# A change to a kernel

A Trainium2 kernel in raw Bass. Each change is traced through the code before it is run; then its result is given, and at the end why.

## The inputs

From the reference program:

~~~python
D_MODEL = 1024
BATCH = 1
SEQ = 256
DEPTH = 2
CHUNK = 64
EPS = 1e-6
ROPE_BASE = 10000.0
RET_HEADS = 4
RET_DIM = 128
RET_VDIM = 128
ATT_HEADS = 8
ATT_DIM = 64
ATT_LEFT_CHUNKS = 8
REL_CLIP = 128
REL_SIZE = CHUNK - 1 + REL_CLIP + 1
SB_HEADS = 16
SB_DIM = 64
SB_BLOCK = 128
N_EXPERTS = 16
N_GROUPS = 4
TOP_K = 2
D_EXPERT = 512
N_EVEN = (DEPTH + 1) // 2
N_ODD = DEPTH // 2
RET_W = RET_HEADS * RET_DIM
RET_VW = RET_HEADS * RET_VDIM
ATT_W = ATT_HEADS * ATT_DIM
EVEN_IN = 2 * RET_W + 2 * RET_VW + 3 * ATT_W
EVEN_MIX = RET_VW + ATT_W
EVEN_SPLITS = (RET_W, 2 * RET_W, 2 * RET_W + RET_VW, 2 * RET_W + 2 * RET_VW,
               2 * RET_W + 2 * RET_VW + ATT_W, 2 * RET_W + 2 * RET_VW + 2 * ATT_W)
SB_W = SB_HEADS * SB_DIM
ODD_IN = 3 * SB_W
HEAD_DIM = 64
ROPE_DIM = HEAD_DIM // 4
ROPE_THETA = 500000.0
Q_BLOCK = 128
FOX_HEADS = D_MODEL // (2 * HEAD_DIM)
NSA_HEADS = D_MODEL // (2 * HEAD_DIM)
NSA_KV_GROUPS = 2
NSA_HPG = NSA_HEADS // NSA_KV_GROUPS
def setup_inputs(seed=0):
    out = dict(first_inputs(seed))
    for name, value in second_inputs(seed + 1).items():
        if name != "x":
            out[name + "_2"] = value
    return out
def setup_inputs(seed=0):
    import zlib
    import numpy as np
    out = dict(_drawn_inputs(seed))
    spreads = {}
    factors = {'att_q_norm_g': 8.0,
     'att_k_norm_g': 3.837,
     'ev_cmp_pos_k_2': 29.431,
     'ev_cmp_pos_v_2': 4.089,
     'od_lambda_2': 8.0,
     'od_subln_g_2': 64.0,
     'att_rel_bias': 3.241}
    for name, (base, spread) in spreads.items():
        noise = np.random.default_rng([zlib.crc32(name.encode()), seed]).standard_normal(out[name].shape)
        drawn = base * np.exp(spread * noise) if base else spread * noise
        out[name] = __import__('jax').numpy.asarray(drawn.astype(out[name].dtype))
    for name, factor in factors.items():
        out[name] = (out[name] * factor).astype(out[name].dtype)
    return out
~~~

## The kernel

This version passes the check below. Parts that the changes do not touch are left out, as marked.

~~~python
import concourse.bass as bass
from concourse import mybir
from contextlib import ExitStack
import numpy as np
F32 = mybir.dt.float32
F32R = mybir.dt.float32r
I32 = mybir.dt.int32
ALU = mybir.AluOpType
ACT = mybir.ActivationFunctionType
AX = mybir.AxisListType
S, D = 256, 1024
TB = S // 128
KD = D // 128
CHUNK = 64
RET_HEADS, RET_DIM = 4, 128
ATT_HEADS = 8
HD = 64
EXPERTS, GROUPS, PER_GROUP, D_EXP = 16, 4, 4, 512
D_FF = 2816
EVEN_IN, ODD_IN, EV_IN, OD_IN = 3584, 3072, 2848, 3072
# ... lines 21 to 26 left out
NEG = -1.0e30
# ... lines 28 to 30 left out
PASSES = GROUPS
# ... lines 32 to 37 left out
    def __init__(self, sem, at=0):
        self.sem, self.at, self.n = sem, at, 0
# ... lines 40 to 44 left out
class Plan:
# ... lines 46 to 67 left out
    def tiles_of(self, count, **kind):
        return [self.tile(**kind) for _ in range(count)]
# ... lines 70 to 81 left out
def make_plan():
# ... lines 83 to 92 left out
    def ada(count):
        for _ in range(count):
            kind = dict(user="pe", split=False) if len(st["ada"]) in ADA_ON_PE else dict(user="ada")
            st["ada"].append(p.tiles_of(2, **kind))
    def experts(l):
        st[f"moe{l}"] = p.tiles_of(PASSES * PASS_TILES)[0]
# ... lines 99 to 106 left out
    for l in range(2):
        p.turn(f"mem{l}", KD)
        st[f"kv{l}"] = []
        for _ in range(2):
# ... lines 111 to 113 left out
    for j in range(7):
        group("even_in", "act")
        ada(ADA_EVEN.count(j))
    ada(ADA_A0)
    proj("even_out", D, "dve")
# ... lines 119 to 127 left out
    proj("odd_out", D, "dve")
# ... lines 129 to 136 left out
    proj("ev_out", D, "dve")
# ... lines 138 to 142 left out
    proj("od_out", D, "dve")
# ... lines 144 to 146 left out
    return p, st
def build(nc, a, out):
    plan, st = make_plan()
# ... lines 150 to 157 stand in the diff
        HI = sb("weights_high", [128, SPLITS, TILE], F32R)
        LO = sb("weights_low", [128, SPLITS, TILE], F32R)
        PARTS = sb("features_parts", [128, 5120], F32R)
        X = sb("x_state", [128, TB, D])
        NB = sb("normed", [128, TB, D])
        PR = sb("projected", [128, TB * EVEN_IN])
        QK = sb("qk_features", [128, 16, S])
        AUX = sb("aux", [128, 3072])
        GB = sb("row_gains", [128, 3, D])
        MK = sb("mem_keys", [128, 2, 2, S])
        MV = sb("mem_values", [128, 2, TB, MEM_W])
        CS = sb("constants", [128, a["consts"].shape[1]])
# ... lines 170 to 173 left out
        CF = sb("c_features", [128, KD])
# ... lines 175 to 179 left out
        SCR = sb("scratch", [128, 8, 384])
        ST = sb("small", [128, 320])
        VAR = sb("variance", [128, 32])
        ROOT = sb("root", [128, 32])
        RSD = sb("reciprocal_root", [128, 32])
# ... lines 185 to 188 left out
        KEY = sb("slot_key", [128, TB])
# ... lines 190 to 202 left out
        before = CS[:, 128:256]
        strict = CS[:, 128:512]
        upto = CS[:, 512:640]
        after = CS[:, 640:768]
        iota = CS[:, 768:896]
# ... lines 208 to 218 left out
        MEM_HT = [HT, PR[:, 2048:4096].rearrange("p (k n) -> p k n", k=KD)]
        MEM_WEIGHTS = [x.rearrange("p (k n) -> p k n", k=KD)
                 for x in (AUX[:, 0:2048], SCR[:, :, :].rearrange("p a n -> p (a n)")[:, 0:2048], QK[:, 8:16, :].rearrange("p a b -> p (a b)"), PR[:, 5120:7168])]
# ... lines 222 to 224 left out
        HH, HL = [PARTS[:, 2048 * i:2048 * (i + 1)].rearrange("p (k n) -> p k n", k=KD) for i in range(2)]
        ACC = [GB[:, 2, 512 * i:512 * (i + 1)] for i in range(2)]
        FIRST_ACC = [PR[:, 4096:4608], PR[:, 4608:5120]]
        SCRF = SCR[:, :, :].rearrange("p a n -> p (a n)")
        PS = ctx.enter_context(nc.psum_tensor("banks", [128, 8, 512], F32))
        B = [PS[:, i, :] for i in range(8)]
# ... lines 231 to 234 left out
        def a0_squares(tb, j):
            at = EVEN_IN * tb + 1536
            return PR[:, at:at + 512] if j == 2 else SCRF[:, 1536 + 512 * tb:2048 + 512 * tb]
        def pview(n):
            return PR[:, 0:TB * n].rearrange("p (t n) -> p t n", t=TB)
# ... lines 240 to 252 left out
        turned = sem("transposed")
# ... lines 254 to 259 left out
        var_ready, root_ready, normed = sem("variance_ready"), sem("root_ready"), sem("normed")
# ... lines 261 to 283 left out
        plan_ready = sem("routing_ready")
        router_ready = sem("router_products")
        ffn_gate, ffn_up, ffn_silu, ffn_he = sem("ffn_gate"), sem("ffn_up"), sem("ffn_silu"), sem("ffn_hidden")
# ... lines 287 to 293 stand in the diff
        slots_chosen, gathered, backs_turned = sem("slots_chosen"), sem("tokens_gathered"), sem("backs_turned")
        xg_taken, xg_high, xg_split = sem("gathered_taken"), sem("gathered_high"), sem("gathered_split")
        backs_copied, keys_lowered = sem("backs_copied"), sem("keys_lowered")
        ovf = [{n: sem(f"over{l}_" + n) for n in NAMES} for l in range(2)]
# ... lines 298 to 300 left out
        SG = [QF[:, 1024 + 512 * i:1536 + 512 * i] for i in range(2)]
        HE = [QF[:, 2048 + 512 * i:2560 + 512 * i] for i in range(2)]
        HET = [QF[:, 3072 + 512 * i:3584 + 512 * i] for i in range(2)]
# ... lines 304 to 312 stand in the diff
        FHH, FHL = PARTS[:, 4096:4608], PARTS[:, 4608:5120]
        def slot(n):
            return W[:, n % RING, :]
# ... lines 316 to 329 left out
        PLACE = {x: i for i, x in enumerate(PASS_ORDER)}
# ... lines 331 to 342 left out
        TAIL = PR[:, TB * EV_IN:]
        CT, VC, VB, KC = TAIL[:, 0:256], TAIL[:, 256:384], TAIL[:, 384:896], TAIL[:, 896:926]
        KD4 = NB[:, :, 512:1024].rearrange("p t (x n) -> p t x n", x=4)
        XS = [NB[:, i, 0:496].rearrange("p (k n) -> p k n", k=16) for i in range(2)]
        CP = NB[:, 0, 512:768].rearrange("p (t n) -> p t n", t=TB)
        PCT = TAIL[:, 926:1182]
# ... lines 349 to 351 left out
        DIAG = PR[:, 6144:6400].rearrange("p (t n) -> p t n", t=TB)
        JUNK = [PR[:, 2048 + 512 * i:2560 + 512 * i] for i in range(4)]
        class Pairs:
            def __init__(self, name, P=None):
# ... lines 356 to 358 left out
                self.first, self.first_out, count, self.out_banks = {
# ... lines 360 to 364 left out
                self.items = [self.item(i, P) for i in range(count)]
            def item(self, i, P):
# ... lines 367 to 377 left out
                for e in range(2):
                    h, rows = 2 * p + e, slice(HD * e, HD * (e + 1))
                    own = slice(HD * e, HD * e + 8)
                    scores = []
                    for tb in range(TB):
                        here, n = slice(tb * 128, (tb + 1) * 128), self.keys[tb]
# ... lines 384 to 393 left out
                    if kind == "a0":
                        masks = [bias[:, h, 0:128], bias[:, h, 128:384]]
                        v = [P[:, jb, 3072 + HD * h:3072 + HD * (h + 1)] for jb in range(TB)]
# ... lines 397 to 399 left out
                    else:
                        masks = causal
                        at = 1024 + HD * h if kind == "fox" else (2440, 2696)[b] + HD * (h // 4)
                        v = [P[:, jb, at:at + HD] for jb in range(TB)]
# ... lines 404 to 407 left out
            def score_cols(self, tb):
                at = sum(self.keys[:tb])
                return slice(at, at + self.keys[tb])
# ... lines 411 to 413 left out
            def turned(self, t, e):
# ... lines 415 to 435 left out
        def _(eng):
# ... lines 437 to 483 left out
            def overflow(l):
# ... lines 485 to 488 left out
                with eng.If(over == 1):
                    eng.wait_ge(split_ready, 2 * (tiles[base + PASSES * PASS_TILES + SPLITS - 1]["split"] + 1))
                    for i, (kind, e) in enumerate(PASS_ORDER):
                        for half in range(2):
                            n = 2 * i + half
                            if n >= RING:
                                eng.wait_ge(ovf[l]["used"], n - RING + 1)
                            eng.dma_start(expert_slot(slot(n), kind), expert_source(l, kind, group, e, half))\
                                .then_inc(ovf_loaded[l][n % RING], 16)
                    eng.wait_ge(ovf[l]["used"], PASS_TILES)
# ... lines 499 to 565 left out
        def _(eng):
# ... lines 567 to 587 left out
            def features_wait(count=1):
# ... lines 589 to 612 left out
            def finish_chunk(mm, q):
                c = chunks[q]
                count = used if c["ready"][0] == "weights_used" else half
                mm.then_inc(*count.up())
# ... lines 617 to 640 left out
            def features_of_x(first=0):
                for tb in range(TB):
                    stay_busy(0, 0 if tb else 12)
                    normed_n[0] += 1
                    eng.wait_ge(normed, normed_n[0])
# ... lines 646 to 689 left out
            def modulate_a0(x):
# ... lines 691 to 696 left out
                for i, t in enumerate(st["ada"][j]):
# ... lines 698 to 705 left out
            def turn_normed(name, before=0, busy=()):
                stay_busy(0, before)
                normed_n[0] += 1
                eng.wait_ge(normed, normed_n[0])
                turn(name, lambda i, tb: NB[:, tb, i * 128:(i + 1) * 128], busy)
            def attention(pairs, between=lambda t: None, first=lambda t: None):
                n, u0, o0 = len(pairs.items), pairs.first, pairs.first_out
                nb = len(pairs.out_banks)
                for t in range(n + 2):
# ... lines 715 to 727 left out
                    if t >= 2:
# ... lines 729 to 737 left out
                        if joins and d["opens"]:
                            eng.matmul(o[:, 0:S], VB[:, 128 * d["p"]:128 * (d["p"] + 1)], PCT, start=True, stop=False,
                                       skip_group_check=True)
                        for jb in range(TB):
                            to = slice(128, 256) if jb and not pairs.wide else slice(0, 256)
                            for e in range(2):
                                part = pairs.turned(t - 2, e)[:, 256 * jb:256 * jb + to.stop - to.start]
# ... lines 745 to 762 left out
            def differences(P):
                for t in range(ATT_HEADS + 2):
                    if t < ATT_HEADS:
                        if t >= 2:
                            eng.wait_ge(diff_shifted, 4 * (t - 1))
                        for tb in range(TB):
                            n = 128 * (tb + 1)
                            for i in range(2):
                                rows = slice(HD * i, HD * (i + 1))
# ... lines 772 to 776 left out
                    if t >= 2:
# ... lines 778 to 782 left out
                        v = [P[:, jb, 2048 + 128 * h:2048 + 128 * (h + 1)] for jb in range(TB)]
# ... lines 784 to 794 left out
                                               diff_probs_at(h, 0)[:, i * 128:(i + 1) * 128], ident)
                        mm.then_inc(diff_turned, 1)
            def gather(G):
# ... lines 798 to 807 stand in the diff
                for tb in range(TB):
                    mm = eng.matmul(B[3][:, 256:260], SEL[:, tb, :], CMB[:, tb, :], start=(tb == 0), stop=(tb == TB - 1))
                mm.then_inc(backs_turned, 1)
            def experts_pass(m, P, G, wait_tile, exact):
# ... lines 812 to 819 left out
                def gate_or_up(b, e):
                    if e >= 2 and b == 0:
                        eng.wait_ge(m["hidden"], P * 4 + (e - 1))
# ... lines 823 to 828 left out
                def turn_hidden(e):
                    eng.wait_ge(m["hidden"], P * 4 + (e + 1))
                    if e >= 2:
                        eng.wait_ge(m["turned_split"], P * 4 + (e - 1))
# ... lines 833 to 837 left out
                    mm.then_inc(m["turned"], 1)
                def down(e, halves=(0, 1)):
                    eng.wait_ge(m["turned_split"], P * 4 + (e + 1))
# ... lines 841 to 854 left out
                for e in range(1, 4):
# ... lines 856 to 858 left out
                    if e < 3:
                        if e == 1 and not exact:
                            eng.wait_ge(m["y_taken"], P + 1)
                        down(e - 1)
                if not exact:
                    eng.wait_ge(m["hidden"], P * 4 + 3)
                    gather(G + 1)
                down(2, (0,))
# ... lines 867 to 879 stand in the diff
                    for k in range(KD):
                        mm = eng.matmul(B[6][:, tb * 16:(tb + 1) * 16], HT[:, k, tb * 128:(tb + 1) * 128], RW[:, k, :],
                                        start=(k == 0), stop=(k == KD - 1))
# ... lines 883 to 891 left out
                eng.matmul(B[7][:, 8:12], ones, hot[:, 0, :], start=True, stop=False)
                eng.matmul(B[7][:, 8:12], ones, hot[:, 1, :], start=False, stop=True).then_inc(router_ready, 1)
            def experts(l):
# ... lines 895 to 900 stand in the diff
                first_split = tiles[base]["split"]
                with eng.Fori(0, PASSES) as p:
                    def wait_tile(i):
                        eng.wait_ge(split_ready, p * 2 * PASS_TILES + 2 * (first_split + i + 1))
                        return high(first_split + i), low(first_split + i)
# ... lines 906 to 914 stand in the diff
                        eng.wait_ge(ovf_loaded[l][i % RING], 16 * (i // RING + 1))
# ... lines 916 to 923 stand in the diff
                    mm = eng.matmul(B[4 + q % 4][:, 0:256], left, right, start=i == 0, stop=i == len(steps) - 1)
                finish_chunk(mm, q)
            def mem_keys(l):
                qs, w = st[f"kv{l}"][0], MEM_WEIGHTS[2 * l + 0]
                eng.wait_ge(kv_loaded[2 * l + 0], 16)
                for i, q in enumerate(qs):
                    exact_chunk(q, [(w[:, k, i * 128:(i + 1) * 128], MEM_HT[l][:, k, :]) for k in range(KD)])
            def mem_values(l):
                qs, w = st[f"kv{l}"][1], MEM_WEIGHTS[2 * l + 1]
                eng.wait_ge(kv_loaded[2 * l + 1], 16)
                for tb, q in enumerate(qs):
# ... lines 935 to 939 left out
            turn("mem1", lambda i, tb: NB[:, tb, i * 128:(i + 1) * 128])
# ... lines 941 to 953 left out
            def turn_a0(x, at):
                if x >= 2:
                    eng.wait_ge(a0_taken, x - 1)
                for i in range(2):
                    for tb in range(TB):
                        dst = B[x % 2][:, i * S + tb * 128:i * S + (tb + 1) * 128]
# ... lines 960 to 1001 left out
            def in_a0(t):
# ... lines 1003 to 1005 left out
                if t == 1:
                    modulate_a0(4)
                    eng.wait_ge(a0_mixed, 1)
                    for k in range(RET_HEADS):
                        for tb in range(TB):
                            at = S * (k % 2) + 128 * tb
# ... lines 1012 to 1038 left out
            def stick_scores(t, stop):
# ... lines 1040 to 1042 left out
                for to, keys, asks in ((slice(0, 256), slice(0, 128), slice(0, 256)),
# ... lines 1044 to 1237 left out
        def _(eng):
# ... lines 1239 to 1259 left out
            def high_features(k, count, taken=None):
                if taken is not None:
                    for s in turn_taken:
                        eng.wait_ge(s, taken)
                eng.activation(HH[:, k:k + count, :], HT[:, k:k + count, :], ACT.Copy).then_inc(features_high, 1)
            def take_turned(name, dst, affine=None, split=False):
                first, items = turns[name]
                for i in range(items):
                    x = first + i
                    if x % 2 == 0:
                        eng.wait_ge(turned, x + 1)
                        if affine is None or affine(i) is None:
                            ins = eng.activation(dst(i), B[x % 4][:, 0:S], ACT.Copy)
                        else:
                            g, s = affine(i)
                            if s is None:
                                ins = eng.activation(dst(i), B[x % 4][:, 0:S], ACT.Copy, scale=g)
                            else:
                                ins = eng.activation(dst(i), B[x % 4][:, 0:S], ACT.Identity, scale=g, bias=s)
                        ins.then_inc(turn_taken[0], 1)
# ... lines 1280 to 1282 left out
            def take_features(count, gain=lambda k: 1.0, first=0):
                for k in range(count):
                    features[0] += 1
                    eng.wait_ge(feature_turned, features[0])
                    eng.activation(HH[:, k, :], B[first + k % 4][:, 0:S], ACT.Copy, scale=gain(k)).then_inc(features_high, 1)
            def take_chunks(qs, dst):
                for i, q in enumerate(qs):
                    c = chunks[q]
                    if c["evac"] == "act":
                        eng.wait_ge(by_name[c["ready"][0]], c["ready"][1])
                        o = dst(i)
                        eng.activation(o, B[4 + q % 4][:, 0:o.shape[-1]], ACT.Copy).then_inc(copied["act"], 1)
# ... lines 1295 to 1344 left out
            def norm_whole_x(done):
                warm(ACT.Sqrt)
                for tb in range(TB):
# ... lines 1348 to 1350 left out
                    eng.activation(ROOT[:, 2 + tb:3 + tb], SS[:, 4 + tb:5 + tb], ACT.Sqrt, scale=1.0 / D, bias=EPS_[:, :])\
# ... lines 1352 to 1354 left out
            def norm_project(name, done):
                qs = [(q, j, tb) for j, (_, pair_) in enumerate(st[name]) for tb, q in enumerate(pair_)]
                warm(ACT.Sqrt)
                for j, (ts, _) in enumerate(st[name]):
# ... lines 1359 to 1364 left out
            def attention(pairs, ahead=(), between=lambda t: None):
                n, u0, o0 = len(pairs.items), pairs.first, pairs.first_out
                for t in range(n + 2):
# ... lines 1368 to 1375 left out
                    if 1 <= t <= n:
# ... lines 1377 to 1380 left out
                        eng.activation(pairs.turned(t - 1, 0), B[4][:, 0:pairs.width], ACT.Copy)\
                           .then_inc(probs_copied[0], 1)
                    if t >= 2 and pairs.items[t - 2]["closes"]:
                        d = pairs.items[t - 2]
                        eng.wait_ge(values_ready, u0 + t - 1)
                        eng.activation(HH[:, d["k"], :], pairs.out_bank(d["out"])[:, 0:S], ACT.Copy).then_inc(out_high, 1)
# ... lines 1387 to 1389 left out
            def differences(ahead):
                n = ATT_HEADS
                for t in range(n + 3):
# ... lines 1393 to 1400 left out
                    if 1 <= t <= n:
# ... lines 1402 to 1405 left out
                        eng.activation(diff_turned_at(h), B[4 + h % 2][:, 0:384], ACT.Copy).then_inc(diff_copied, 1)
                    if t >= 3:
# ... lines 1408 to 1410 left out
                        for tb in range(TB):
                            eng.wait_ge(diff_out, 2 * h + tb + 1)
                            eng.activation(PR[:, 6144 + 128 * tb:6272 + 128 * tb], NB[:, tb, 128 * h:128 * (h + 1)], ACT.Square,
# ... lines 1414 to 1425 left out
            def high_gathered(G):
                eng.wait_ge(xg_taken, G * 8 + 8)
                eng.activation(XGH, XG, ACT.Copy).then_inc(xg_high, 1)
            def experts_pass(m, P, G, l, y, used_at, high_at, exact):
# ... lines 1430 to 1435 left out
                def silu(e):
                    eng.wait_ge(m["used"], used_at(2 * PLACE["g", e] + 1))
                    if e >= 2:
                        eng.wait_ge(m["hidden"], P * 4 + (e - 1))
                    eng.activation(SG[e % 2], B[4 + 2 * (e % 2)][:, :], ACT.Silu).then_inc(m["silu"], 1)
                def take_hidden(e):
                    eng.wait_ge(m["turned"], P * 4 + (e + 1))
# ... lines 1443 to 1445 left out
                    eng.activation(dst, B[2 + e % 2][:, :], ACT.Copy)\
                       .then_inc(m["turned_split" if exact else "turned_high"], 1)
                split_to(5)
                silu(0)
                split_to(8)
                silu(1)
# ... lines 1452 to 1454 left out
                silu(2)
# ... lines 1456 to 1458 left out
                silu(3)
# ... lines 1460 to 1467 left out
                split_to(25)
                if not exact:
                    high_gathered(G + 1)
# ... lines 1471 to 1479 stand in the diff
                splits(first["split"] + SPLITS)
                for half in range(2):
                    take_gathered(5 * l, l, half)
                high_gathered(5 * l)
                with eng.Fori(0, PASSES) as p:
                    def high_at(i):
                        t = tiles[first["n"] + i]
                        for x in range(2):
# ... lines 1488 to 1490 left out
                            eng.activation(half_of(high(t["split"]), x), half_of(slot(t["n"]), x), ACT.Copy)\
                               .then_inc(high_ready, 1)
                    experts_pass(moe, p + PASSES * l, p + 5 * l, l, p,
                                 lambda i: p * PASS_TILES + (first["order"] + i + 1), high_at, False)
                at_split[0] += PASSES * PASS_TILES
                over = eng.value_load(FLAG[0:1, 0:1], min_val=0, max_val=1)
                with eng.If(over == 1):
                    experts_pass(ovf[l], 0, 5 * l + 4, l, 0, lambda i: i + 1, None, True)
# ... lines 1499 to 1505 left out
            for tb in range(TB):
                square(NB[:, tb, :], PR[:, tb * D:(tb + 1) * D], tb)
            eng.wait_ge(squares, sq[0])
            take_root(SS, TB, D)
# ... lines 1510 to 1514 left out
            for tb in range(TB):
                square(PR[:, tb * D:(tb + 1) * D], X[:, tb, :], tb)
            eng.wait_ge(squares, sq[0])
            take_root(SS, TB, D)
# ... lines 1519 to 1526 left out
            def take_a0(x, gain=1.0):
                eng.wait_ge(a0_turned, x + 1)
                eng.activation(QK[:, 2 * x:2 * x + 2, :].rearrange("p k n -> p (k n)"), B[x % 2][:, :], ACT.Copy, scale=gain)\
                    .then_inc(a0_taken, 1)
            for j, (ts, qs) in enumerate(st["even_in"]):
# ... lines 1532 to 1535 left out
                for tb, q in enumerate(qs):
# ... lines 1537 to 1539 left out
                    eng.activation(P0[:, tb, at:at + 512], B[4 + q % 4][:, :], ACT.Silu if j == 6 else ACT.Copy)\
# ... lines 1541 to 1555 left out
            def in_a0(t):
                if t == 1:
                    for i in range(2):
                        features[0] += 2
                        eng.wait_ge(feature_turned, features[0])
                        eng.activation(HH[:, 2 * i:2 * i + 2, :].rearrange("p k n -> p (k n)"), B[2 + i][:, :], ACT.Copy)\
# ... lines 1562 to 1577 left out
            for t in range(STICKS + 3):
# ... lines 1579 to 1591 left out
                if 2 <= t < STICKS + 2:
                    eng.wait_ge(stick_valued, t - 1)
                    eng.activation(HH[:, t - 2, :], B[6][:, 0:S], ACT.Copy).then_inc(stick_high, 1)
# ... lines 1595 to 1605 left out
            for j, (ts, qs) in enumerate(st["ev_in"]):
                lo = 512 * EV_ORDER[j]
                splits(first_split + (4, 6, 8, 10, 11, 12)[j])
                if j == 4:
                    eng.wait_ge(gates_summed, 1)
                    eng.activation(CT, B[2][:, 0:S], ACT.Copy).then_inc(gates_copied, 1)
# ... lines 1612 to 1629 left out
            eng.activation(KC, B[2][:, 0:30], ACT.Copy).then_inc(*done.up())
            eng.activation(VC[0:CMP_N, :], B[3][0:CMP_N, 0:128], ACT.Copy).then_inc(cmp_act, 1)
# ... lines 1632 to 1647 left out
            def feed_forward(l):
# ... lines 1649 to 1651 left out
                def step(s, used_at, high_at, first=False):
                    for f in range(2):
# ... lines 1654 to 1659 left out
                        eng.activation(FSG[f], B[f][:, 0:S], ACT.Silu).then_inc(ffn_silu, 1)
# ... lines 1661 to 1663 left out
                def high_hidden():
                    eng.activation(FHH, FHE, ACT.Copy).then_inc(ffn_high, 1)
# ... lines 1666 to 1712 left out
        def _(eng):
            vec = Count(vec_done)
            V = eng.tensor_tensor
# ... lines 1716 to 1735 left out
            def low_features(k, count):
                parts[0] += 1
                eng.wait_ge(features_high, parts[0])
                V(HL[:, k:k + count, :], HT[:, k:k + count, :], HH[:, k:k + count, :].bitcast(F32), ALU.subtract).then_inc(features_split, 1)
            def take_turned(name, dst, affine=None, split=False):
                first, items = turns[name]
                for i in range(items):
# ... lines 1743 to 1745 left out
                    if x % 2 == 1:
                        eng.wait_ge(turned, x + 1)
                        if affine is None or affine(i) is None:
                            ins = eng.tensor_copy(dst(i), B[x % 4][:, 0:S])
                        else:
                            g, s = affine(i)
                            if s is None:
                                ins = eng.tensor_scalar(dst(i), B[x % 4][:, 0:S], g, None, ALU.mult)
                            else:
                                ins = eng.tensor_scalar(dst(i), B[x % 4][:, 0:S], g, s, ALU.mult, ALU.add)
                        ins.then_inc(turn_taken[1], 1)
# ... lines 1757 to 1764 left out
            def normalise(src):
                sqn[0] += TB
                root(TB)
                for tb in range(TB):
                    ins = eng.tensor_scalar(NB[:, tb, :], src(tb), RSD[:, tb:tb + 1], None, ALU.mult)
                ins.then_inc(normed, 1)
# ... lines 1771 to 1792 left out
            taken = copied["dve"]
            def low_parts(count, gain=None, first=0):
                for k in range(count):
                    parts[0] += 1
                    eng.wait_ge(features_high, parts[0])
                    if gain is None:
                        ins = V(HL[:, k, :], B[first + k % 4][:, 0:S], HH[:, k, :].bitcast(F32), ALU.subtract)
                    else:
                        ins = eng.scalar_tensor_tensor(out=HL[:, k, :], in0=B[first + k % 4][:, 0:S], scalar=gain(k),
                                                       in1=HH[:, k, :].bitcast(F32), op0=ALU.mult, op1=ALU.subtract)
                    ins.then_inc(features_split, 1)
# ... lines 1804 to 1811 left out
            def add_normed(gain, places, done):
                seen = set()
                for i, (bank, h, tb) in enumerate(places):
# ... lines 1815 to 1819 left out
                    V(NB[:, tb, to], B[bank][:, :], GB[:, gain, to], ALU.mult).then_inc(taken, 1)
                    if tb in seen:
                        root_taken(tb)
                        eng.wait_ge(taken, done - 3 + i)
# ... lines 1824 to 1828 left out
            def diagonal(tb):
                root_taken(2 + tb)
                eng.tensor_scalar(DIAG[:, tb, :], ident, RSD[:, 2 + tb:3 + tb], None, ALU.mult).then_inc(normed, 1)
# ... lines 1832 to 1842 left out
            def add_normed_project(name, gain):
                splits(tiles[st[name][1][0][1]]["split"] + 3)
                places = [(4 + q % 4, j, tb) for j, (_, qs) in enumerate(st[name]) for tb, q in enumerate(qs)]
                add_normed(gain, places, chunks[st[name][1][1][1]]["done"])
                norm_new_x()
            def rotate(v, cos, sin, half, tmp):
# ... lines 1849 to 1852 left out
                V(x1, tmp[0], tmp[1], ALU.subtract).then_inc(*vec.up())
                V(x2, tmp[2], tmp[3], ALU.add).then_inc(*vec.up())
                settle()
            def attention(pairs, ahead=(), between=lambda t: None):
                n, u0, o0 = len(pairs.items), pairs.first, pairs.first_out
                for t in range(n + 3):
                    if 1 <= t <= n:
# ... lines 1860 to 1868 left out
                        for e in range(2):
                            for tb in range(TB):
                                p = pairs.probs(t - 1, e)[:, pairs.score_cols(tb)]
                                ins = eng.tensor_scalar(p, p, r[:, 2 * e + tb:2 * e + tb + 1], None, ALU.mult)
                            ins.then_inc(probs_scaled, 1)
# ... lines 1874 to 1883 left out
                    if 1 <= t <= n:
# ... lines 1885 to 1888 left out
                        eng.tensor_copy(pairs.turned(t - 1, 1), B[5][:, 0:pairs.width]).then_inc(probs_copied[1], 1)
# ... lines 1890 to 1932 left out
            def ada_steps(count):
                for _ in range(count):
# ... lines 1935 to 1943 left out
                    if k == 0:
                        if n >= 4:
                            eng.wait_ge(mod_ready, n - 1)
                        ins = eng.tensor_scalar(acc, w, CF[:, 0:1], None, ALU.mult)
                    else:
# ... lines 1949 to 1952 left out
                        ins = eng.scalar_tensor_tensor(out=acc, in0=w, scalar=CF[:, k:k + 1], in1=acc, op0=ALU.mult,
                                                       op1=ALU.add)
                    ins.then_inc(*(vec.up() if k % 2 == 0 else (ada_summed, 1)))
# ... lines 1956 to 1985 left out
            def route(l):
# ... lines 1987 to 1996 left out
                for tb in range(TB):
                    V(G[tb], other[tb], own[tb], ALU.is_gt).then_inc(*vec.up())
                    V(E[tb], other[tb], own[tb], ALU.is_equal).then_inc(*vec.up())
# ... lines 2000 to 2031 left out
                V(hot, mark, wide(gid.unsqueeze(2), 128, TB, GROUPS), ALU.is_equal).then_inc(groups_chosen, 1)
# ... lines 2033 to 2065 left out
                settle()
                V(KEY[:, :], pos, gb, ALU.add).then_inc(*vec.up())
                eng.tensor_copy(FLAG[:, :], ST[:, 222:224]).then_inc(plan_ready, 1)
# ... lines 2069 to 2075 stand in the diff
                V(XGL, XG, XGH.bitcast(F32), ALU.subtract).then_inc(xg_split, 1)
            def copy_back(G, i):
                eng.wait_ge(backs_turned, G + 1)
                eng.tensor_copy(BACK[:, bass.ds(i * S, S)], B[3][:, 0:S])
                eng.tensor_copy(WSL, B[3][:, 256:260]).then_inc(backs_copied, 1)
            def experts_pass(m, P, G, p, used_at, low_at, exact):
# ... lines 2082 to 2087 left out
                def hidden(e):
                    eng.wait_ge(m["silu"], P * 4 + (e + 1))
                    eng.wait_ge(m["used"], used_at(2 * PLACE["u", e] + 1))
                    if e >= 2:
                        eng.wait_ge(m["turned"], P * 4 + (e - 1))
                    eng.scalar_tensor_tensor(out=HE[e % 2], in0=SG[e % 2], scalar=WSL[:, e:e + 1],
                                             in1=B[5 + 2 * (e % 2)][:, :], op0=ALU.mult, op1=ALU.mult)\
                       .then_inc(m["hidden"], 1)
                def low_turned(e):
                    if not exact:
                        eng.wait_ge(m["turned_high"], P * 4 + (e + 1))
                        V(HETL[e % 2], B[2 + e % 2][:, :], HETH[e % 2].bitcast(F32), ALU.subtract).then_inc(m["turned_split"], 1)
                if not exact:
                    eng.wait_ge(backs_turned, G + 1)
                    eng.tensor_scalar(KEY[:, :], KEY[:, :], -float(SLOTS), None, ALU.add).then_inc(keys_lowered, 1)
                split_to(5)
                if not exact:
                    eng.wait_ge(keys_lowered, P + 1)
# ... lines 2106 to 2108 left out
                hidden(0)
# ... lines 2110 to 2112 left out
                hidden(1)
# ... lines 2114 to 2116 left out
                hidden(2)
# ... lines 2118 to 2120 left out
                hidden(3)
                if not exact:
                    eng.wait_ge(m["hidden"], P * 4 + 4)
                    copy_back(G + 1, p + 1)
                split_to(24)
                low_turned(3)
                split_to(25)
# ... lines 2128 to 2133 stand in the diff
                    n = n0 + c + 1
                    eng.wait_ge(m["scattered"], n)
                    V(TMP[c % 2], B[4 + c][:, :], GB[:, 1, h * 512:(h + 1) * 512], ALU.mult)\
                        .then_inc(m["multiplied"], 1)
                    eng.wait_ge(m["multiplied"], n)
                    xs = X[:, tb, h * 512:(h + 1) * 512]
# ... lines 2140 to 2145 stand in the diff
                splits(first["split"] + SPLITS)
                copy_back(5 * l, 0)
                low_gathered(5 * l)
                eng.wait_ge(backs_copied, 5 * l + 1)
                with eng.Fori(0, PASSES) as p:
# ... lines 2151 to 2155 left out
                    experts_pass(moe, p + PASSES * l, p + 5 * l, p,
                                 lambda i: p * PASS_TILES + (first["order"] + i + 1), low_at, False)
                at_split[0] += PASSES * PASS_TILES
                add_scattered(moe, l, 4 * l)
                over = eng.value_load(FLAG[0:1, 0:1], min_val=0, max_val=1)
                with eng.If(over == 1):
                    experts_pass(ovf[l], 0, 5 * l + 4, 0, lambda i: i + 1, None, True)
                    add_scattered(ovf[l], l, 0)
# ... lines 2164 to 2166 left out
            eng.memset(FINI[:, :], 0.0).then_inc(moe["y_taken"], 1)
# ... lines 2168 to 2170 left out
            normalise(lambda tb: PR[:, tb * D:(tb + 1) * D])
# ... lines 2172 to 2178 left out
            eng.wait_ge(turned, turns["mem1"][0] + KD)
# ... lines 2180 to 2190 left out
            def in_even(j):
                if j in (1, 2, 5):
                    ada_take((0, 4, 5, 0, 0, 6)[j], (2, 3))
                if j == 2:
                    eng.wait_ge(copied["act"], chunks[st["even_in"][1][1][1]]["done"])
                    eng.wait_ge(late_loaded, LATE)
                    tmp = [NB[:, i // 2, (i % 2) * 512:(i % 2 + 1) * 512].rearrange("p (h n) -> p h n", h=8) for i in range(4)]
# ... lines 2198 to 2201 left out
                if j == 3:
                    eng.wait_ge(a0_squared, 4)
                    for x in range(2):
                        for tb in range(TB):
                            to = 16 * tb + 8 * x
                            ins = eng.tensor_reduce(VAR[:, to:to + 8], a0_squares(tb, 2 + x).rearrange("p (h n) -> p h n", h=8),
                                                    AX.X, ALU.add)
                    ins.then_inc(var_ready, 1)
                if j == 4:
                    root(32)
                    eng.wait_ge(copied["act"], chunks[st["even_in"][3][1][1]]["done"])
                    for tb in range(TB):
                        q = P0[:, tb, 2048:3072].rearrange("p (h n) -> p h n", h=16)
                        ins = V(q, q, wide(RSD[:, 16 * tb:16 * tb + 16].unsqueeze(2), 128, 16, HD), ALU.mult)
                    ins.then_inc(a0_normed, 1)
# ... lines 2217 to 2228 left out
            def in_a0(t):
                if t == 0:
# ... lines 2231 to 2233 left out
                    for h in range(RET_HEADS):
                        for tb in range(TB):
                            at = 256 * (h % 2) + 128 * tb
                            ins = eng.scalar_tensor_tensor(out=NB[:, tb, 128 * h:128 * (h + 1)], in0=B[2 + h // 2][:, at:at + 128],
                                                           scalar=RSD[:, 4 * tb + h:4 * tb + h + 1],
                                                           in1=P0[:, tb, 1536 + 128 * h:1664 + 128 * h], op0=ALU.mult, op1=ALU.mult)
                    ins.then_inc(a0_mixed, 1)
                    ada_steps(KD)
                if t == 1:
                    take_a0(3)
                    for i in range(2):
# ... lines 2245 to 2247 left out
                        V(hl, B[2 + i][:, :], hh.bitcast(F32), ALU.subtract).then_inc(features_split, 2)
# ... lines 2249 to 2269 left out
            eng.tensor_scalar(minus_upto, before, 1.0, None, ALU.subtract).then_inc(*vec.up())
            eng.tensor_scalar(minus_ones, ones, -1.0, None, ALU.mult).then_inc(*vec.up())
            eng.tensor_copy(stick_ident, ident).then_inc(*vec.up())
            eng.tensor_scalar(stick_mask, strict, 1.0, 2.0 ** 100, ALU.subtract, ALU.mult).then_inc(*vec.up())
# ... lines 2274 to 2277 left out
            for t in range(STICKS + 3):
                if t >= 3:
                    eng.wait_ge(stick_high, t - 2)
                    V(HL[:, t - 3, :], B[6][:, 0:S], HH[:, t - 3, :].bitcast(F32), ALU.subtract).then_inc(stick_split, 1)
# ... lines 2282 to 2340 left out
            def in_ev(j):
# ... lines 2342 to 2351 left out
                if j == 2:
# ... lines 2353 to 2364 left out
                    for at in (0, 64):
                        eng.scalar_tensor_tensor(out=LF[:, :, at:at + 8], in0=zf, scalar=0.0, in1=az, op0=ALU.min,
                                                 op1=ALU.subtract).then_inc(*vec.up())
# ... lines 2368 to 2404 left out
            def in_b0(t):
                if t == 0:
# ... lines 2407 to 2423 left out
                    V(CPh, CPh, wide(mx.unsqueeze(2), 128, 16, 16), ALU.subtract).then_inc(*vec.up())
# ... lines 2425 to 2441 left out
                if t == 3:
                    eng.wait_ge(cmp_pe, 5)
                    for tb in range(TB):
                        ins = eng.tensor_copy(PCT[:, 128 * tb:128 * (tb + 1)], B[2 + tb][:, 384:512])
                    ins.then_inc(pct_copied, 1)
# ... lines 2447 to 2455 left out
            def feed_forward(l):
# ... lines 2457 to 2459 left out
                def step(s, used_at, low_at, first=False):
                    if not first:
                        eng.wait_ge(ffn_ready, s)
                    for f in range(2):
# ... lines 2464 to 2468 left out
                        V(FHE[:, f * S:(f + 1) * S], FSG[f], B[2 + f][:, 0:S], ALU.mult).then_inc(ffn_he, 1)
                        low_at(f)
                    eng.wait_ge(ffn_high, s + 1)
                    V(FHL, FHE, FHH.bitcast(F32), ALU.subtract).then_inc(ffn_ready, 1)
# ... lines 2473 to 2505 left out
            def in_od(j):
                if j == 1:
                    await_act()
                    V(LAM, VAR[:, 31:32], VAR[:, 30:31], ALU.subtract).then_inc(*vec.up())
# ... lines 2510 to 2535 left out
        def _(eng):
# ... lines 2537 to 2545 left out
            for at in (CHUNK, 256 + CHUNK):
                ins = eng.memset(bias[0:CHUNK, :, at:at + CHUNK], NEG)
            ins.then_inc(bias_masked, 1)
# ... lines 2549 to 2622 left out
    at = np.clip(np.arange(S)[:, None] - np.arange(S)[None, :], -(CHUNK - 1), 128) + CHUNK - 1
# ... lines 2624 to 2640 left out
~~~

## The check

Each version is built for the chip and then run in the instruction-level simulator with its race detector on. The run must end, and the outputs must be finite and agree with the reference within bounds. A version can fail by a data race, a semaphore race, a deadlock, NaN or inf, wrong values, a read of memory that it has not written, or a refusal by the build. The simulator fills memory that was never written with NaN and refuses most reads of bytes that still belong to an earlier tile.

## Change 1, to the kernel above

~~~diff
--- before.py
+++ after.py
@@ -150,8 +150,12 @@
     tiles, chunks, turns = plan.tiles, plan.chunks, plan.turns
     ctx = ExitStack()
     with ctx:
+        places = {}
         def sb(name, shape, dt=F32):
+            places[name] = nc.sbuf_base
             return ctx.enter_context(nc.sbuf_tensor(name, shape, dt))
+        def rounded(name, columns):
+            return nc.alloc_sbuf_tensor_at(name + "_rounded", [128, columns], F32R, offset=places[name])
         def sem(name):
             return ctx.enter_context(nc.semaphore(name))
         W = sb("weight_ring", [128, RING, TILE])
@@ -287,7 +291,7 @@
         out_stored = sem("out_stored")
         gates_loaded = sem("gate_biases_loaded")
         ffn_high, ffn_ready, c_ready = sem("ffn_hidden_high"), sem("ffn_hidden_split"), sem("c_ready")
-        NAMES = ["silu", "hidden", "turned", "turned_high", "turned_split", "y_taken", "scattered", "multiplied", "added",
+        NAMES = ["silu", "hidden", "turned", "turned_high", "turned_split", "y_high", "y_taken", "scattered", "multiplied", "added",
                  "used"]
         moe = {n: sem("moe_" + n) for n in NAMES[:-1]}
         moe["used"] = weights_used
@@ -304,9 +308,16 @@
         TMP = HE
         XGH, XGL = PARTS[:, 0:1024], PARTS[:, 1024:2048]
         HETH, HETL = [[PARTS[:, at + 512 * i:at + 512 * (i + 1)] for i in range(2)] for at in (2048, 3072)]
-        YE = PR[:, 0:4096]
+        rows_high, rows_split = sem("token_rows_high"), sem("token_rows_split")
+        PRR, SCRR, AUXR, NBR = [rounded(name, n) for name, n in (("projected", 5632), ("scratch", 3072), ("aux", 3072),
+                                                                 ("normed", TB * D))]
+        YH = PRR[:, 0:4096]
+        YL = [SCRR[:, 0:2048], AUXR[:, 0:2048]]
+        NH = [SCRR[:, 2048:3072], AUXR[:, 2048:3072]]
+        NL = [NBR[:, tb * D:(tb + 1) * D] for tb in range(TB)]
+        CHOSEN = PRR[:, 4096:4352].rearrange("p (t n) -> p t n", t=TB)
         SEL = PR[:, 4096:4352].rearrange("p (t n) -> p t n", t=TB)
-        BACK = PR[:, 4352:5632]
+        BACK = PRR[:, 4352:5632]
         WSL = PR[:, 5632:5636]
         FSG = [PR[:, 256 * i:256 * (i + 1)] for i in range(2)]
         FHE = PR[:, 512:1024]
@@ -798,10 +809,11 @@
                 eng.wait_ge(slots_chosen, G + 1)
                 for b in range(2):
                     for k in range(4):
+                        at, dst = slice((4 * b + k) * 128, (4 * b + k + 1) * 128), B[4 + b][:, k * 128:(k + 1) * 128]
                         for tb in range(TB):
-                            mm = eng.matmul(B[4 + b][:, k * 128:(k + 1) * 128],
-                                            NB[:, tb, (4 * b + k) * 128:(4 * b + k + 1) * 128], SEL[:, tb, :],
-                                            start=(tb == 0), stop=(tb == TB - 1))
+                            chosen = CHOSEN[:, tb, :]
+                            eng.matmul(dst, NH[tb][:, at], chosen, start=tb == 0, stop=False)
+                            mm = eng.matmul(dst, NL[tb][:, at], chosen, start=False, stop=tb == TB - 1)
                     mm.then_inc(gathered, 1)
                 for tb in range(TB):
                     eng.transpose(B[3][:, tb * 128:(tb + 1) * 128], SEL[:, tb, :], ident)
@@ -867,13 +879,18 @@
                 turn_hidden(3)
                 down(2, (1,))
                 down(3)
-            def scatter(m, count, sources):
+            def scatter(m, taken, sources):
                 for c in range(4):
                     h, tb = c // 2, c % 2
-                    for i, (back, y) in enumerate(sources):
-                        mm = eng.matmul(B[4 + c][:, :], BACK[:, back * S + tb * 128:back * S + (tb + 1) * 128],
-                                        YE[:, y * D + h * 512:y * D + (h + 1) * 512],
-                                        start=(i == 0), stop=(i == len(sources) - 1))
+                    backs = [BACK[:, back * S + tb * 128:back * S + (tb + 1) * 128] for back, _ in sources]
+                    for i, (_, y) in enumerate(sources):
+                        eng.matmul(B[4 + c][:, :], backs[i], YH[:, y * D + h * 512:y * D + (h + 1) * 512],
+                                   start=i == 0, stop=False)
+                    if c == 0:
+                        eng.wait_ge(m["y_taken"], taken)
+                    for i, (_, y) in enumerate(sources):
+                        mm = eng.matmul(B[4 + c][:, :], backs[i], YL[h][:, y * 512:(y + 1) * 512],
+                                        start=False, stop=i == len(sources) - 1)
                     mm.then_inc(m["scattered"], 1)
             def route(l):
                 for tb in range(TB):
@@ -895,6 +912,7 @@
                 route(l)
                 base = st[f"moe{l}"]
                 stay_busy(0, 8)
+                eng.wait_ge(rows_split, l + 1)
                 gather(5 * l)
                 stay_busy(0, 11)
                 eng.wait_ge(backs_copied, 5 * l + 1)
@@ -906,9 +924,9 @@
                     experts_pass(moe, p + PASSES * l, p + 5 * l, wait_tile, False)
                 used.n += PASSES * PASS_TILES
                 stay_busy(2, 8)
-                eng.wait_ge(moe["y_taken"], PASSES * (l + 1) + 1)
                 eng.wait_ge(xg_split, 5 * l + 5)
-                scatter(moe, l, [(i, i) for i in range(PASSES)])
+                eng.wait_ge(moe["y_high"], PASSES * (l + 1))
+                scatter(moe, PASSES * (l + 1) + 1, [(i, i) for i in range(PASSES)])
                 over = eng.value_load(FLAG[0:1, 0:1], min_val=0, max_val=1)
                 with eng.If(over == 1):
                     def wait_over(i):
@@ -916,8 +934,8 @@
                         return slot(i), slot(i)
                     eng.wait_ge(moe["added"], 4 * (l + 1))
                     experts_pass(ovf[l], 0, 5 * l + 4, wait_over, True)
-                    eng.wait_ge(ovf[l]["y_taken"], 1)
-                    scatter(ovf[l], l, [(PASSES, 0)])
+                    eng.wait_ge(ovf[l]["y_high"], 1)
+                    scatter(ovf[l], 1, [(PASSES, 0)])
             def exact_chunk(q, steps):
                 bank_free(q)
                 for i, (left, right) in enumerate(steps):
@@ -1471,9 +1489,12 @@
                 split_to(27)
                 eng.wait_ge(m["used"], used_at(2 * PLACE["d", 3] + 1))
                 for h in range(2):
-                    ins = eng.activation(YE[:, bass.ds(y * D + h * 512, 512)], B[h][:, :], ACT.Copy)
-                ins.then_inc(m["y_taken"], 1)
+                    ins = eng.activation(YH[:, bass.ds(y * D + h * 512, 512)], B[h][:, :], ACT.Copy)
+                ins.then_inc(m["y_high"], 1)
             def experts(l):
+                for tb in range(TB):
+                    ins = eng.activation(NH[tb], NB[:, tb, :], ACT.Copy)
+                ins.then_inc(rows_high, 1)
                 eng.wait_ge(router_ready, 2 * l + 1)
                 eng.activation(ST[:, 0:32], B[6][:, 0:32], ACT.Sigmoid).then_inc(*told.up())
                 first = tiles[st[f"moe{l}"]]
@@ -2069,7 +2090,7 @@
                 settle()
             def choose(G):
                 for tb in range(TB):
-                    ins = eng.tensor_scalar(SEL[:, tb, :], iota, KEY[:, tb:tb + 1], None, ALU.is_equal)
+                    ins = eng.tensor_scalar(CHOSEN[:, tb, :], iota, KEY[:, tb:tb + 1], None, ALU.is_equal)
                 ins.then_inc(slots_chosen, 1)
             def low_gathered(G):
                 eng.wait_ge(xg_high, G + 1)
@@ -2128,6 +2149,11 @@
                 if not exact:
                     low_gathered(G + 1)
                 split_to(27)
+                eng.wait_ge(m["y_high"], P + 1)
+                for h in range(2):
+                    ins = V(YL[h][:, bass.ds(p * 512, 512)], B[h][:, :],
+                            YH[:, bass.ds(p * D + h * 512, 512)].bitcast(F32), ALU.subtract)
+                ins.then_inc(m["y_taken"], 1)
             def add_scattered(m, l, n0):
                 for c in range(4):
                     h, tb = c // 2, c % 2
@@ -2140,6 +2166,10 @@
                     V(xs, xs, TMP[c % 2], ALU.add).then_inc(m["added"], 1)
                 eng.wait_ge(m["added"], n0 + 4)
             def experts(l):
+                eng.wait_ge(rows_high, l + 1)
+                for tb in range(TB):
+                    ins = V(NL[tb], NB[:, tb, :], NH[tb].bitcast(F32), ALU.subtract)
+                ins.then_inc(rows_split, 1)
                 route(l)
                 choose(5 * l)
                 first = tiles[st[f"moe{l}"]]
~~~

### Trace

1. The diff, in order.
   - `sb` records `nc.sbuf_base`, and `rounded` allocates an F32R tensor at that offset.
   - `NAMES` gains `y_high`.
   - New views: `YH` (PR 0:4096), `YL` (SCR and AUX 0:2048), `NH` (SCR and AUX 2048:3072), `NL` (all of NB), `CHOSEN` (PR 4096:4352), and `BACK` as F32R.
   - `gather` uses two matmuls per `tb`.
   - `scatter` takes a high round, then a low round behind `y_taken`.
   - PE waits on `rows_split` before the first gather, and the old `y_taken` waits ahead of `scatter` become `y_high`.
   - ACT writes `YH` and `NH`, incrementing `y_high` and `rows_high`.
   - DVE writes `CHOSEN`, `YL` and `NL`, incrementing `y_taken` and `rows_split`.

2. Extents. PR has 2*3584 = 7168 columns, and `PRR` takes 5632. SCR is 8*384 = 3072 and AUX is 3072, both covered exactly. NB is 2*1024 = 2048. `YL[h]` holds y = 0..3 at 512y, ending at 2048, where `NH` begins. `YH` ends at 4096, `CHOSEN` at 4352, `BACK` (5*256 = 1280) at 5632, where `WSL` starts. Nothing overlaps and no new space is taken. Does the recorded offset equal the tensor's start? It does if the base is already aligned when `sb` is called. The allocator's rounding is not printed, and the rows shown are whole multiples of 32 bytes except for the unknown constants width.

3. Operand legality. `YH`, `NH`, `NL`, `YL`, `CHOSEN` and `BACK` are each written through an F32R view by ACT or DVE, and PE reads those same views, so both operands of every changed matmul are F32R. The transpose still reads `SEL`, the F32 view of the `CHOSEN` bytes; 0 and 1 are exact in either type. The `CMB` matmul stays F32 on both sides. DVE subtracts take either two SBUF inputs starting at partition 0 or one PSUM input with one SBUF input, which respects the one-PSUM-input limit.

4. `y_taken` arithmetic. `FINI` memset gives 1. The DVE end of pass P now adds 1, so after pass P the count is P+2. `down` at pass P waits for P+1: pass 0 needs 1, pass 2 needs 3 (after pass 1), pass 3 needs 4. For l=0 scatter waits for 5, reached after pass 3. For l=1, P runs 4..7, the waits are 5..8, and scatter needs 9. All counts match, and DVE is now the only incrementer.

5. `y_high` arithmetic. ACT adds one per pass, DVE waits for P+1, and PE waits for 4 or 8. In overflow, `ovf[l]` has its own semaphore, P = 0: DVE waits for 1, PE for 1, then `scatter(ovf[l], 1, ...)` waits for `y_taken` 1. The dictionaries are built from `NAMES`, so the key exists in all three sets. Five semaphores are added; the total cannot be counted from the printed lines.

6. Can ACT and DVE meet in banks 0 and 1? ACT reads both and increments on the second copy; the Trainium skill's ScalarE page describes a pipelined engine, and its PSUM page calls the ACT queue strict FIFO. DVE reads only after `y_high`. PE rewrites the banks only after `y_taken`, incremented by the second DVE subtract. The overflow `down` skips that wait, but PE has already passed the wait for 5 (or 9) in the main scatter. No bank collision is found.

7. Deadlock? DVE now stops at the end of pass p for ACT, which needs the last `d` product from PE. PE needs `low_turned(3)`, `copy_back` and the splits up to 24, all issued by DVE before its `y_high` wait. ACT needs nothing later from DVE. In scatter, PE pauses inside bank 4's group for `y_taken`, while DVE at that point needs only ACT. The chain ends.

8. Scatter accumulation. For c=0 four high products start at i=0 with stop False, then four low products, the last stopping. The group stays alone in its bank. Are banks 4 to 7 free? The retained `xg_split` wait at 5l+5 follows DVE's `hidden(3)` and ACT's silu before it. For overflow, PE's `turn_hidden(3)` waits on `hidden`, which covers bank 7.

9. Gather. At tb=0: NH start, NL; at tb=1: NH, NL with stop. Columns k run one after another, so the `first_mm` clearing of each k finishes before the next group, and earlier columns keep data. `gathered` still increments twice per gather.

10. `NL` overwrites NB in place. Do older readers of NB survive? ACT reads it into `NH` and DVE waits for `rows_high`. Gather was a printed consumer of the normalised rows and now reads `NH`+`NL`; the router reads `HT`. Same-pattern in-place subtraction is elementwise safe.

11. Who orders ACT's read of NB after NB's producer? ACT has no direct wait there. The pass that precedes runs 8 blocks through four banks: `take_turned` reads `B[x % 4]`, ACT for the even blocks and DVE for the odd ones. PE transposes NB only after its wait on `normed`, which DVE's `normalise` increments after writing NB, so ACT's wait on `turned` in `take_turned` lies behind DVE's write of NB. The calls of these passes are in omitted lines.

12. Are SCR and AUX quiet through `experts`? `MEM_WEIGHTS` uses both at 0:2048 only for l=0's memory keys and values, consumed at the beginning. `a0_squares` and the 8-by-384 bias belong to the first attention, finished before. What the sync queue loads into AUX or SCR later, and `route`'s temporaries, are left out, so a prefetch into them cannot be excluded.

13. Overflow rewrites. `YH` y=0 and `YL[h]` 0:512 are rewritten after main scatter: PE waits `added` 4(l+1) before the overflow pass, and ACT and DVE follow its products. For l=1, the first write of `CHOSEN` and `BACK` keeps its former ordering through `route`. That closes.

14. Precision. Selection operands are exact; values are carried as high plus remainder, the pattern used for other products here, so the values should stay near the fp32 result.

15. Weighing. Every printed count, bank and range agrees. The riskiest access is ACT's read of NB into SCR and AUX; the line closing it is `eng.wait_ge(turned, x + 1)` in `take_turned`, behind PE's wait on `normed`. Residual risk is a data race with an unprinted user of NB, AUX or SCR. The forecast is a pass.

Verdict before the run: it passes the check (chance of passing: 69 in 100).

### Result

The version read memory that it had not written, or went out of bounds.

~~~text
RuntimeError: Attempt to read data for sbuf tensor projected (id: 12) accessed memory that's potentially conflicting with
  - projected_rounded_49 (line 158, 
~~~

## Trying a fix

The message, cut after "(line 158,", says that a read through `projected` touched bytes that conflict with `projected_rounded_49`, which `rounded` allocates over PR. `choose` now writes PR columns 4096:4352 through `CHOSEN`, a view of `PRR`. In `gather`, the high and low matmuls read `CHOSEN`, but `eng.transpose(..., SEL[:, tb, :], ident)` and the `CMB` matmul still read `SEL`, cut from PR. Those bytes then belong to the rounded tensor, so the `CMB` matmul's read through the older name is refused. The change set this off by moving the writer and leaving `SEL = PR[:, 4096:4352]`. A repair has to read through the tensor that was written, still as F32. Changing the definition mends every reader at once. `YH`, `NH`, `NL` and `BACK` are written and read through rounded views at every printed place.

~~~diff
--- before.py
+++ after.py
@@ -317,5 +317,5 @@
         NL = [NBR[:, tb * D:(tb + 1) * D] for tb in range(TB)]
         CHOSEN = PRR[:, 4096:4352].rearrange("p (t n) -> p t n", t=TB)
-        SEL = PR[:, 4096:4352].rearrange("p (t n) -> p t n", t=TB)
+        SEL = CHOSEN.bitcast(F32)
         BACK = PRR[:, 4352:5632]
         WSL = PR[:, 5632:5636]
~~~

`SEL` becomes an F32 view of the bytes of `CHOSEN`, in the tensor that `choose` writes, as `HH` is already read through `bitcast(F32)`. Types, shapes, counts and space stay as they were. The remaining risk is a left-out line that reads NB, AUX, SCR or PR after a rounded write without first rewriting it, or a check that objects to any overlapping allocation; then the message would return. A race that the early stop hid is also possible. Chance of passing: 66 in 100.

The patched version passed the check.

The run confirms that the read through `SEL` was the refused one, and shows no other fault within the check; the patched version was not run on a chip. The patch changes only the name under which the bytes are read: address, values and order stay as before, so it quiets the check by meeting its rule. It gives up no overlap and no part of the change. The printed code shows no other place to mend; for the lines left out, only the passing run speaks.

## Why change 1 failed

The deciding rule comes from the stated check and the message: bytes belong to the tensor that last wrote them, and most reads under another tensor's name are refused. Before the change, `choose` wrote through `SEL` and PE read through `SEL`, both views of `PR`. `choose` increments `slots_chosen` on its last write and PE waits for it before gathering, so by the code a chip would read the right data either way (not run).

The trace in hindsight. Step 3 went wrong. It wrote "The transpose still reads `SEL`, the F32 view of the `CHOSEN` bytes; 0 and 1 are exact in either type." and, of the matmul whose read was refused, "The `CMB` matmul stays F32 on both sides." It judged dtype only and took two tensors at one address for one tensor to the checker, although `alloc_sbuf_tensor_at(name + "_rounded", ...)` creates a separate named one.

Step 2's "Nothing overlaps" held for columns and missed that `SEL` and `CHOSEN` cover the same 4096:4352 under two tensors. Its remark that the rows shown are multiples of 32 bytes is false for `KEY`, whose row is `TB` = 2 floats or 8 bytes; `KEY` is allocated after the four overlaid tensors, so nothing turned on it.

Step 13 closed `CHOSEN` by ordering alone. Step 15 called ACT's read of NB the riskiest access and put the residual risk in a data race; the fault was neither. It also named step 11's chain as the closing line, although step 11 says that the calls of these passes are in omitted lines. The patched version leaves that access unchanged and passed with the race detector on. The trace named no definite fault.

To carry over. When a change lays a second named tensor over an existing one and moves a write to it, list every remaining read of those bytes and check that each goes through the tensor that wrote them; a matching address, value and semaphore do not satisfy this simulator.
